# Timing of the copy-back of transposed hidden blocks in the feed-forward token products

A Trainium2 kernel in Tile, reviewed for correctness before it was run.

## The reference

~~~python
import jax, jax.numpy as jnp
from jax import lax
import numpy as np
D_MODEL = 1024
BATCH = 1
SEQ = 512
DEPTH = 2
MEM_LEN = 256
HEAD_DIM = 64
N_SB_HEADS = 8
N_FOX_HEADS = 8
N_MEM_HEADS = 4
MEM_HEAD_DIM = 128
SB_W = N_SB_HEADS * HEAD_DIM
FOX_W = N_FOX_HEADS * HEAD_DIM
MEM_W = N_MEM_HEADS * MEM_HEAD_DIM
N_BRANCH = 3
IN_W = 3 * SB_W + 3 * FOX_W + N_FOX_HEADS + MEM_W
D_FF = ((8 * D_MODEL // 3 + 127) // 128) * 128
Q_BLOCK = 128
RMS_EPS = 1e-6
kernel_name = 'hybrid_sb_fox_mem_macaron'
def _rmsnorm(t, g):
    t32 = t.astype(jnp.float32)
    t32 = t32 * lax.rsqrt(jnp.mean(t32 * t32, axis=-1, keepdims=True) + RMS_EPS)
    return t32.astype(t.dtype) * g
def _swiglu(t, w_gate, w_up, w_down):
    return (jax.nn.silu(t @ w_gate) * (t @ w_up)) @ w_down
def _split_heads(t, n_heads):
    b, s, _ = t.shape
    return t.reshape(b, s, n_heads, -1).transpose(0, 2, 1, 3)
def _merge_heads(t):
    b, h, s, d = t.shape
    return t.transpose(0, 2, 1, 3).reshape(b, s, h * d)
def _query_blocks(t):
    b, h, s = t.shape[:3]
    t = t.reshape((b, h, s // Q_BLOCK, Q_BLOCK) + t.shape[3:])
    return jnp.moveaxis(t, 2, 0)
def _unblock(o):
    nb, b, h, blk, d = o.shape
    return jnp.moveaxis(o, 0, 2).reshape(b, h, nb * blk, d)
def _stick_breaking_attention(q, k, v):
    b, h, s_len, d = q.shape
    scale = d ** -0.5
    key_pos = jnp.arange(s_len)
    def block(args):
        qb, i = args
        z = jnp.einsum('bhqd,bhkd->bhqk', qb, k).astype(jnp.float32) * scale
        q_pos = i * Q_BLOCK + jnp.arange(Q_BLOCK)
        mask = key_pos[None, :] < q_pos[:, None]
        log_beta = jax.nn.log_sigmoid(z)
        log_not = jnp.where(mask, log_beta - z, 0.0)
        log_between = lax.cumsum(log_not, axis=3, reverse=True) - log_not
        w = jnp.where(mask, jnp.exp(log_beta + log_between), 0.0)
        return jnp.einsum('bhqk,bhkd->bhqd', w.astype(v.dtype), v)
    out = lax.map(block, (_query_blocks(q), jnp.arange(s_len // Q_BLOCK)))
    return _unblock(out)
def _forgetting_attention(q, k, v, log_f):
    b, h, s_len, d = q.shape
    scale = d ** -0.5
    key_pos = jnp.arange(s_len)
    c = lax.cumsum(log_f.astype(jnp.float32), axis=2)
    neg = jnp.finfo(jnp.float32).min
    def block(args):
        qb, cb, i = args
        z = jnp.einsum('bhqd,bhkd->bhqk', qb, k).astype(jnp.float32) * scale
        z = z + cb[..., :, None] - c[..., None, :]
        q_pos = i * Q_BLOCK + jnp.arange(Q_BLOCK)
        mask = key_pos[None, :] <= q_pos[:, None]
        p = jax.nn.softmax(jnp.where(mask, z, neg), axis=-1)
        return jnp.einsum('bhqk,bhkd->bhqd', p.astype(v.dtype), v)
    out = lax.map(block, (_query_blocks(q), _query_blocks(c), jnp.arange(s_len // Q_BLOCK)))
    return _unblock(out)
def _memory_attention(q, k, v):
    z = jnp.einsum('bhqd,bhkd->bhqk', q, k).astype(jnp.float32) * (q.shape[-1] ** -0.5)
    p = jax.nn.softmax(z, axis=-1)
    return jnp.einsum('bhqk,bhkd->bhqd', p.astype(v.dtype), v)
def setup_inputs(seed: int = 0) -> dict:
    key = jax.random.key(seed)
    ks = jax.random.split(key, 32)
    L = DEPTH
    def w(k, shape, fan_in):
        return jax.random.normal(k, shape, jnp.float32) * (fan_in ** -0.5)
    def gain(k, shape):
        return 1.0 + 0.05 * jax.random.normal(k, shape, jnp.float32)
    return {
        'x': jax.random.normal(ks[0], (BATCH, SEQ, D_MODEL), jnp.float32),
        'mem': jax.random.normal(ks[1], (BATCH, MEM_LEN, D_MODEL), jnp.float32),
        'ffn1_pre_g': gain(ks[2], (L, D_MODEL)),
        'ffn1_post_g': gain(ks[3], (L, D_MODEL)),
        'ffn1_w_gate': w(ks[4], (L, D_MODEL, D_FF), D_MODEL),
        'ffn1_w_up': w(ks[5], (L, D_MODEL, D_FF), D_MODEL),
        'ffn1_w_down': w(ks[6], (L, D_FF, D_MODEL), D_FF),
        'mix_pre_g': gain(ks[7], (L, D_MODEL)),
        'mix_post_g': gain(ks[8], (L, D_MODEL)),
        'w_in': w(ks[9], (L, D_MODEL, IN_W), D_MODEL),
        'b_forget': 2.0 + 0.5 * jax.random.normal(ks[10], (L, N_FOX_HEADS), jnp.float32),
        'mem_norm_g': gain(ks[11], (D_MODEL,)),
        'w_mem_kv': w(ks[12], (L, D_MODEL, 2 * MEM_W), D_MODEL),
        'w_gate': w(ks[13], (L, D_MODEL, N_BRANCH * D_MODEL), D_MODEL),
        'b_gate': 0.02 * jax.random.normal(ks[14], (L, N_BRANCH * D_MODEL), jnp.float32),
        'w_br_sb': w(ks[15], (L, SB_W, D_MODEL), SB_W),
        'w_br_fox': w(ks[16], (L, FOX_W, D_MODEL), FOX_W),
        'w_br_mem': w(ks[17], (L, MEM_W, D_MODEL), MEM_W),
        'w_out': w(ks[18], (L, D_MODEL, D_MODEL), D_MODEL),
        'ffn2_pre_g': gain(ks[19], (L, D_MODEL)),
        'ffn2_post_g': gain(ks[20], (L, D_MODEL)),
        'ffn2_w_gate': w(ks[21], (L, D_MODEL, D_FF), D_MODEL),
        'ffn2_w_up': w(ks[22], (L, D_MODEL, D_FF), D_MODEL),
        'ffn2_w_down': w(ks[23], (L, D_FF, D_MODEL), D_FF),
    }
def reference(x, mem, ffn1_pre_g, ffn1_post_g, ffn1_w_gate, ffn1_w_up, ffn1_w_down,
              mix_pre_g, mix_post_g, w_in, b_forget, mem_norm_g, w_mem_kv, w_gate, b_gate,
              w_br_sb, w_br_fox, w_br_mem, w_out,
              ffn2_pre_g, ffn2_post_g, ffn2_w_gate, ffn2_w_up, ffn2_w_down):
    mem_n = _rmsnorm(mem, mem_norm_g)
    split_at = np.cumsum([SB_W, SB_W, SB_W, FOX_W, FOX_W, FOX_W, N_FOX_HEADS])
    h = x
    for l in range(DEPTH):
        f = _swiglu(_rmsnorm(h, ffn1_pre_g[l]), ffn1_w_gate[l], ffn1_w_up[l], ffn1_w_down[l])
        h = h + 0.5 * _rmsnorm(f, ffn1_post_g[l])
        u = _rmsnorm(h, mix_pre_g[l])
        proj = u @ w_in[l]
        q_sb, k_sb, v_sb, q_fx, k_fx, v_fx, f_logit, q_mem = jnp.split(proj, split_at, axis=-1)
        o_sb = _stick_breaking_attention(_split_heads(q_sb, N_SB_HEADS), _split_heads(k_sb, N_SB_HEADS),
                                         _split_heads(v_sb, N_SB_HEADS))
        log_f = jax.nn.log_sigmoid((f_logit + b_forget[l]).astype(jnp.float32)).transpose(0, 2, 1)
        o_fx = _forgetting_attention(_split_heads(q_fx, N_FOX_HEADS), _split_heads(k_fx, N_FOX_HEADS),
                                     _split_heads(v_fx, N_FOX_HEADS), log_f)
        k_mem, v_mem = jnp.split(mem_n @ w_mem_kv[l], 2, axis=-1)
        o_mem = _memory_attention(_split_heads(q_mem, N_MEM_HEADS), _split_heads(k_mem, N_MEM_HEADS),
                                  _split_heads(v_mem, N_MEM_HEADS))
        g_sb, g_fx, g_mem = jnp.split(jax.nn.sigmoid(u @ w_gate[l] + b_gate[l]), N_BRANCH, axis=-1)
        merged = (g_sb * (_merge_heads(o_sb) @ w_br_sb[l])
                  + g_fx * (_merge_heads(o_fx) @ w_br_fox[l])
                  + g_mem * (_merge_heads(o_mem) @ w_br_mem[l]))
        h = h + _rmsnorm(merged @ w_out[l], mix_post_g[l])
        f = _swiglu(_rmsnorm(h, ffn2_pre_g[l]), ffn2_w_gate[l], ffn2_w_up[l], ffn2_w_down[l])
        h = h + 0.5 * _rmsnorm(f, ffn2_post_g[l])
    return h
_drawn_inputs = setup_inputs
def setup_inputs(seed=0):
    import zlib
    import numpy as np
    out = dict(_drawn_inputs(seed))
    spreads = {}
    factors = {'mem_norm_g': 5.854, 'b_gate': 7.169}
    for name, (base, spread) in spreads.items():
        noise = np.random.default_rng([zlib.crc32(name.encode()), seed]).standard_normal(out[name].shape)
        drawn = base * np.exp(spread * noise) if base else spread * noise
        out[name] = __import__('jax').numpy.asarray(drawn.astype(out[name].dtype))
    for name, factor in factors.items():
        out[name] = (out[name] * factor).astype(out[name].dtype)
    return out
~~~

## The kernel before

This version passed the check below.

Parts that the change does not touch are left out, as marked.

~~~python
import itertools
from contextlib import ExitStack, contextmanager
import concourse.bass as bass
import concourse.tile as tile
from concourse import mybir
from concourse.masks import make_identity
from concourse._compat import with_exitstack
F32 = mybir.dt.float32
F32R = mybir.dt.float32r
BF16 = mybir.dt.bfloat16
U16 = mybir.dt.uint16
AF = mybir.ActivationFunctionType
ALU = mybir.AluOpType
AX = mybir.AxisListType
PSUM = bass.MemoryType.PSUM
P = 128
EPS = 1e-6
@with_exitstack
def kernel_body(
    ctx: ExitStack,
    tc: tile.TileContext,
    x: bass.AP,
# ... lines 23 to 46 left out
):
    nc = tc.nc
    _, S, D = x.shape
    M = mem.shape[1]
    L = w_in.shape[0]
    NT = S // P
    ND = D // P
    MT = M // P
    HD = 64
    NP = 4
    NH = 8
    HEAD_ROWS = ((slice(0, HD), slice(HD, P), 0), (slice(HD, P), slice(0, HD), 1))
    NMH = 4
    NF = 22
    FC = 8
    NC = 2
    TRI = (0, 512, 896, 1152)
    TRIW = 1280
    QLO = (0, 128, 256, 256)
    cst = ctx.enter_context(tc.tile_pool(name="cst", bufs=1))
    sb = ctx.enter_context(tc.tile_pool(name="sb", bufs=1))
    ps = ctx.enter_context(tc.tile_pool(name="ps", bufs=1, space=PSUM))
    nc.scalar.preload_act_table_set("natural_log_exp_and_others")
    ident = cst.tile([P, P], F32, name="ident")
    make_identity(nc, ident)
    ident16 = cst.tile([P, P], BF16, name="ident16")
    eps_t = cst.tile([P, 1], F32, name="eps_t")
    nc.vector.memset(eps_t[:], D * EPS)
    one_t = cst.tile([P, 1], F32, name="one_t")
    nc.vector.memset(one_t[:], 1.0)
    causal16 = cst.tile([P, P], BF16, name="causal16")
    sel = cst.tile([104, NH], F32, name="sel")
    def tmp(name):
        return sb.tile([P, S], F32, tag="f32t", bufs=5, name=name)
    BUFS = {"u": 2, "v": 6, "q": 2, "k": 2, "o": 8, "tri": 2, "raw": 2, "rs": 1, "cs": 1, "wh": 4, "wl": 4, "f": 4}
    def stile(shape, tag, name, dt=F32R):
        return sb.tile(shape, dt, tag=tag, bufs=BUFS[tag], name=name)
    def blk(tag, name):
        return stile([P, 2, S], tag, name)
    def pbank(tag, name):
        return ps.tile([P, S], F32, tag=tag, bufs=4, name=name)
    gain_srcs = (ffn1_pre_g, ffn1_post_g, mix_pre_g, mix_post_g, ffn2_pre_g, ffn2_post_g)
    memg = cst.tile([P, ND], F32, name="memg")
    nbgate = cst.tile([P, L, 3 * ND], F32, name="nbgate")
    bgate = cst.tile([P, L, 3 * ND], F32, name="bgate")
    bfor = cst.tile([NH, L], F32, name="bfor")
# ... lines 93 to 124 left out
    def in_order(*engines):
# ... lines 126 to 131 left out
        for e in engines:
            prev = next((i for i in reversed(traced[:at]) if i.engine == e.engine), None)
            for i in traced[at:]:
                if i.engine == e.engine:
                    if prev is not None:
                        tc.add_manual_dep(i, prev.name, nosync, reason="in_order")
                    prev = i
    HALVES = (slice(0, S // 2), slice(S // 2, S))
    FULL = slice(0, S)
    def split(h_ap, l_ap, src, scale=None, later=False):
# ... lines 142 to 147 left out
        if later:
            return make
        both.append(make())
        if Q.pinned:
            for ins in both:
# ... lines 153 to 179 left out
    PE_US = 1 / 2370.0
# ... lines 181 to 213 left out
    class BlockUnit(Unit):
        BLOCKS = ((0, 0), (1, 0), (0, 0), (1, 1), (1, 1), (0, 0), (1, 0))
# ... lines 216 to 266 left out
    RINGS = {"raw": BUFS["raw"], "o": 0, "v": 0}
    class Queue:
        AHEAD = 4
# ... lines 270 to 275 left out
        def add(self, units, run, ready=None):
            self.jobs.append((units, run, ready))
            return len(self.jobs)
        def step(self, limit):
# ... lines 280 to 330 left out
        def spawn(self, chain):
            self.chains.append([self.t, chain])
        def weave(self, chain, limit, must=0):
            self.chains, self.t = [], 0.0
# ... lines 335 to 353 left out
    Q = Queue()
    hT = []
    hsave = nc.dram_tensor("hsave", (NT, P, D), F32, kind="Internal").ap()
    gsave = [nc.dram_tensor(f"gsave{l}", (ND, P, S), F32, kind="Internal").ap() for l in range(L)]
    HF = (slice(0, S), slice(S, D))
    FULL_D = slice(0, D)
# ... lines 360 to 362 left out
    RS = -16.0
# ... lines 364 to 375 left out
    class Sub:
# ... lines 377 to 384 left out
        def gains(self, quick=False):
            if quick:
                ones, rows = tmp("ones")[0:1, 0:P], [tmp(f"grow{hf}")[0:1] for hf in range(2)]
                nc.vector.memset(ones, 1.0)
                i, l = self.g_pre
                for row, c in zip(rows, HF):
                    nc.sync.dma_start(row, gain_srcs[i][l:l + 1, c])
                self.gq = stile([P, D], self.tag, "gq" + self.name, F32)
                self.spread = [pbank("mm", f"gq{self.name}_{hf}") for hf in range(2)]
                for pt, row in zip(self.spread, rows):
                    tc.keep_in_program_order(nc.tensor.matmul(pt[:], ones, row, start=True, stop=True))
            if self.g_post is not None:
                self.gp = gain_row(*self.g_post, self.tag, "gp" + self.name)
            if self.g_pre is not None and not quick:
                self.gq = gain_row(*self.g_pre, self.tag, "gq" + self.name)
            self.sf, self.sh = ([sb.tile([P, 6], F32, tag="ns" + x, bufs=NT, name=f"n{x}{self.name}_{t}")
# ... lines 401 to 411 left out
            self.squared(src, self.sf[t], hf, sq[:])
            self.scaled(self.fs[t][:, HF[hf]], src, hf)
        def residual(self, t):
            r = rstd(self.sf[t], 0, 1)
            f, h = self.fs[t], hT[t]
            if self.g_pre is None:
                for c in HF:
                    nc.vector.scalar_tensor_tensor(h[:, c], f[:, c], r, h[:, c], ALU.mult, ALU.add)
                    nc.sync.dma_start(out[0, t * P:(t + 1) * P, c], h[:, c])
            else:
                nc.vector.scalar_tensor_tensor(h[:], f[:], r, h[:], ALU.mult, ALU.add)
                self.squared(h[:], self.sh[t], 0, f[:])
        def normed(self, t, parts=(FULL_D,)):
            r = rstd(self.sh[t], 0)
            for c in parts:
                nc.vector.scalar_tensor_tensor(self.fs[t][:, c], hT[t][:, c], r, self.gq[:, c], ALU.mult, ALU.mult)
        def turned(self, t):
            self.alloc()
            ts_ = slice(t * P, (t + 1) * P)
            for hf in range(2):
                pt = pbank("z", f"ut{self.name}_{t}_{hf}")
                for e in range(4):
                    d = 4 * hf + e
                    nc.tensor.transpose(pt[:, e * P:(e + 1) * P], self.fs[t][:, d * P:(d + 1) * P], ident[:])
                split(self.us[hf][:, :, 0, ts_], self.us[hf][:, :, 1, ts_],
                      pt[:].rearrange("p (e q) -> p e q", e=4), scale=RS)
            self.done.add(t)
        def chain(self, t):
            self.residual(t)
            if self.g_pre is not None:
                yield ("wait", W_H)
                self.normed(t)
                yield ("wait", W_U[t] + self.slack)
                self.turned(t)
                yield ("pe", 0.9)
    W_H, W_U = 4.8, (8.0, 7.0, 6.5, 6.5)
    NG = 2
    ORDER = (0, 2, 1, 3, 4, 5, 6)
    SUM = (0, 1, 2, 0, 2, 0, 0)
    TO = ((0, 0), (0, 0), (1, 1), (0, 1), (0, 1), (1, 1), (1, 0))
    park = [nc.dram_tensor(f"park{i}", (NT, P, D), F32, kind="Internal").ap() for i in range(2 * L)]
    def ffn(l, src, wg, wu, wd, dst, name, spare, parked, plan, aside=None):
        hid, st = {}, {}
        hr, turns = {}, []
        f0 = NC * FC
        tags = ["q"] * 2 + ["o"] * 4
        act = lambda k, c=FULL: quad_act(src.us)(k, c)
        def hidden_rows(i):
            if i not in hr:
                hr[i] = stile([P, FC // 2, S], ("k", "tri")[i // 2], f"hr{name}_{i}", F32)
            return hr[i]
        def hidden(f, pg, pu):
            s = tmp(f"s{name}_{f}")
            nc.scalar.activation(s[:], pg[:], AF.Silu)
            if f < f0:
                nc.vector.tensor_tensor(hidden_rows(2 * f // FC)[:, f % (FC // 2)], pu[:], s[:], ALU.mult)
                return
            nc.vector.tensor_tensor(s[:], pu[:], s[:], ALU.mult)
            hid[f] = blk(tags[f - f0], f"hid{name}_{f}")
            split(hid[f][:, 0], hid[f][:, 1], s[:])
            if f == NF - 1:
                tc.keep_in_program_order(nc.scalar.preload_act_table_set("natural_log_exp_and_others"))
        def halved(f, ug, uu, half):
            if half == 0:
                st["p"] = [pbank("mm", f"p{x}{name}_{f + m}") for x in "gu" for m in range(2)]
            else:
                leave()
                Q.hold, Q.pinned = False, True
                Q.load_ahead()
                Q.pinned = False
            c = HALVES[half]
            for uns, pts in ((ug, st["p"][:2]), (uu, st["p"][2:])):
                for low in (False, True):
                    for un in uns:
                        for k, (m, pt) in itertools.product(range(un.nk), enumerate(pts)):
                            kk, cols = un.k0 + k, slice(m * P, (m + 1) * P)
                            wh, wl = un.h[:, k, cols], un.l[:, k, cols]
                            ah, al = act(kk, c)
                            if low:
                                nc.tensor.matmul(pt[:, c], wh, al, start=False, stop=False, skip_group_check=True)
                                nc.tensor.matmul(pt[:, c], wl, ah, start=False, stop=kk == ND - 1, skip_group_check=True)
                            else:
                                nc.tensor.matmul(pt[:, c], wh, ah, start=kk == 0 and half == 0, stop=False, skip_group_check=True)
                            yield (1 + low) * S // 2 * PE_US
            if half == 1:
                for m in range(2):
                    hidden(f + m, st["p"][m], st["p"][2 + m])
        def leave():
            if parked is not None:
                for t in range(NT):
                    nc.sync.dma_start(parked[t], hT[t][:])
            RINGS["o"] = 4
            Q.fetch_ahead()
        def back():
            RINGS["o"], RINGS["v"] = 0, 2
            new_h(f"f{name}")
            for t in range(NT):
                if parked is not None:
                    nc.sync.dma_start(hT[t][:], parked[t])
                else:
                    nc.sync.dma_start(hT[t][:], x[0, t * P:(t + 1) * P, :])
        def gates(f, ug, ms=range(2)):
            if ms[0] == 0:
                st[f] = [pbank("mm", f"pg{name}_{f + m}") for m in range(2)]
            for m in ms:
                yield from gemm(st[f][m][:], ug, m, act)
        def ups(f, uu, ms=range(2)):
            for m in ms:
                pu = pbank("mm", f"pu{name}_{f + m}")
                yield from gemm(pu[:], uu, m, act)
                hidden(f + m, st[f][m], pu)
        def block(i, j, part):
            return src.us[j][:, :, part, HALVES[i]]
        def sums():
            whole = lambda nm: stile([P, 4, S // 2], "f", nm + name, F32)[:]
            tt = nc.vector.tensor_tensor
            def fp32(i, j):
                t = whole(f"x{i}{j}")
                tt(t, block(i, j, 0).bitcast(F32), block(i, j, 1).bitcast(F32), ALU.add)
                return t
            def pair(n, t):
                h, l = (stile([P, 4, S // 2], "o" if n == 4 else "v", f"u{x}{name}_{n}")[:] for x in "hl")
                split(h, l, t)
                st["u", n] = h, l
            x21 = fp32(1, 0)
            yield
            s = fp32(1, 1)
            yield
            tt(s, x21, s, ALU.add)
            yield
            pair(2, s)
            x11 = fp32(0, 0)
            yield "S1"
            tt(s, s, x11, ALU.subtract)
            pair(3, s)
            yield "S2"
            tt(x11, x11, x21, ALU.subtract)
            tt(s, block(0, 1, 0).bitcast(F32), s, ALU.subtract)
            yield "S3"
            tt(s, s, block(0, 1, 1).bitcast(F32), ALU.add)
            pair(4, s)
            yield "S4"
            pair(5, x11)
        def beside(gen, steps, every):
            for i, us_ in enumerate(gen):
                if i % every == every - 1:
                    next(steps, None)
                yield us_
        def in_product(n):
            if n in (0, 1, 6):
                i, j = ((0, 0), (0, 1), None, None, None, None, (1, 1))[n]
                return [block(i, j, part) for part in range(2)]
            return st["u", n]
        def token_product(ci, up, n, uns):
            nm = f"{name}{'gu'[up]}_{ci}_{n}"
            if n in (0, 1, 2):
                st["c", ci, up, n] = [pbank("z" if n == 0 else "mm", f"pw{nm}_{e}") for e in range(2)]
            if n == 1:
                for e in range(2):
                    nc.scalar.copy(st["c", ci, up, 1][e][:], st["c", ci, up, 0][e][:])
            if n == 0:
                if not up:
                    st["s", ci] = {}
            pts = st["c", ci, up, SUM[n]]
            h, l = in_product(n)
            opens, ends = n in (0, 2), n in (1, 4, 6)
            for un in uns:
                for e in range(2):
                    c = slice(e * P, (e + 1) * P)
                    for k in range(un.nk):
                        kk = un.k0 + k
                        mm3(pts[e][:], h[:, kk, c], l[:, kk, c], un.h[:, k], un.l[:, k], opens and kk == 0,
                            ends and kk == ND // 2 - 1, free=True)
                        yield 3 * S * PE_US
                    turn(un.k0 + e)
            if n == 0:
                return
            q = TO[n]
            g = st["s", ci]
            if not up and q not in g:
                g[q] = stile([P, FC // 2, S // 2], "f", f"s{name}_{ci}_{q[0]}{q[1]}", F32)[:]
            g = g[q]
            r = hidden_rows(2 * ci + q[1])[:, :, HALVES[q[0]]] if up else g
            for e in range(2):
                p = pts[e][:].rearrange("p (f q) -> p f q", f=2)
                re, ge = r[:, 2 * e:2 * e + 2], g[:, 2 * e:2 * e + 2]
                if n in (2, 3):
                    nc.scalar.copy(re, p)
                elif n in (4, 5):
                    nc.vector.tensor_tensor(re, re, p, ALU.add)
                elif up:
                    nc.vector.tensor_tensor(ge, p, ge, ALU.mult)
                else:
                    nc.scalar.activation(re, p, AF.Silu)
            if n in (4, 5):
                if up:
                    nc.vector.tensor_tensor(g, r, g, ALU.mult)
                else:
                    nc.scalar.activation(r, r, AF.Silu)
            if up and n in (1, 4, 5, 6):
                turns.append([nm, g, (2 * ci + q[1], q[0]), n in (1, 5), 0, None])
        def turn(kk):
            for one in turns:
                nm, g, (row, i), own, age, planes = one
                if kk == 1 and age == 0:
                    one[5] = planes = ([stile([P, 2, 2 * S], "rs", "tr" + nm, U16)[:, h] for h in range(2)] if own else
                                       [tmp(f"tr{nm}_{h}")[:].bitcast(U16) for h in range(2)])
                    words = g.rearrange("p f q -> p (f q)").bitcast(U16)
                    for h, plane in enumerate(planes):
                        part = tmp(f"th{nm}_{h}")[:].bitcast(U16)
                        nc.scalar.copy(part, words[:, h::2])
                        nc.sync.dma_start_transpose(plane.rearrange("p (r q) -> p r q", q=P), part)
                if kk in (0, 1) and age == 2:
                    r = hidden_rows(row)[:].bitcast(U16)
                    nc.scalar.copy(r[:, :, i * S + kk:(i + 1) * S:2].rearrange("p f (e q) -> p e f q", e=2),
                                   planes[kk].rearrange("p (e f q) -> p e f q", e=2, q=P))
                if kk == ND // 2 - 1:
                    one[4] += 1
            turns[:] = [one for one in turns if one[4] < 3]
        def token_products(ci, up):
            w, nm = (wu if up else wg)[l, :, ci * FC * P:(ci + 1) * FC * P], f"{'gu'[up]}{name}_{ci}"
            keep = Keep(lambda k0: stile([P, 2, S], "o", f"t{nm}_{k0}", F32)[:])
            places, had = itertools.cycle(("raw", "o", "o")), {}
            for n in ORDER:
                uns = [BlockUnit(n, w, ND // 2, k, 2, S, keep, f"{nm}_{n}_{k}", n in (2, 4) or next(places))
                       for k in range(0, ND // 2, 2)]
                if n in (2, 4):
                    for un, of in zip(uns, had[n - 2 + (n == 4)]):
                        un.inherits(of)
                had[n] = uns
                run = lambda n=n, uns=uns: token_product(ci, up, n, uns)
                early = ci == 0 and not up and n in ORDER[:4]
                yield uns, (lambda run=run: beside(run(), itertools.islice(st["some"], 1), 2)) if early else run
        def down_from(t, hf, pt):
            nc.scalar.copy(pt, dst.fs[t][:, HF[hf]])
        def first_factor(ci, n):
            a = lambda i, j: hr[2 * ci + j][:, :, HALVES[i]]
            nm = f"{name}_{ci}_{n}"
            h, l = (stile([P, FC // 2, S // 2], "v", f"a{x}{nm}")[:] for x in "hl")
            if n == 2:
                st["s", ci] = stile([P, FC // 2, S // 2], "v", f"as{nm}", F32)[:]
            s = st.get(("s", ci))
            if n == 2:
                nc.vector.tensor_tensor(s, a(1, 0), a(1, 1), ALU.add)
            elif n == 3:
                nc.vector.tensor_tensor(s, s, a(0, 0), ALU.subtract)
            elif n == 4:
                nc.vector.tensor_tensor(s, a(0, 1), s, ALU.subtract)
            elif n == 5:
                nc.vector.tensor_tensor(s, a(0, 0), a(1, 0), ALU.subtract)
            src = (a(0, 0), a(0, 1), s, s, s, s, a(1, 1))[n]
            split(h, l, src)
            st["a", ci, n] = h, l
        DOWN = [(ci, n) for ns in ((0,), (1,), (2,), (3, 4), (5,), (6,)) for ci in range(NC) for n in ns]
        def product(at, uns):
            ci, n = DOWN[at]
            first, last = ci == 0, ci == NC - 1
            if at == 0:
                RINGS["o"] = 2
                dst.begin()
            if at + 1 < len(DOWN):
                first_factor(*DOWN[at + 1])
            if first and n in (0, 2):
                st["b", SUM[n]] = [pbank("z", f"pd{name}_{n}_{e}") for e in range(2)]
            pts = st["b", SUM[n]]
            h, l = st.pop(("a", ci, n))
            opens, ends = first and n in (0, 2), last and n in (1, 4, 6)
            for un in uns:
                for e in range(2):
                    c = slice(e * P, (e + 1) * P)
                    for k in range(un.nk):
                        kk = un.k0 + k
                        mm3(pts[e][:], h[:, kk, c], l[:, kk, c], un.h[:, k], un.l[:, k], opens and kk == 0,
                            ends and kk == FC // 2 - 1, free=True)
                        yield 3 * S * PE_US
                    turn(un.k0 + e)
            if not last:
                return
            if n == 0:
                st["b", 1] = [pbank("z", f"pd{name}_1_{e}") for e in range(2)]
                for e in range(2):
                    nc.scalar.copy(st["b", 1][e][:], pts[e][:])
                return
            i, hf = TO[n]
            for e in range(2):
                f = dst.fs[2 * i + e][:, HF[hf]]
                if n in (4, 5):
                    nc.vector.tensor_tensor(f, f, pts[e][:], ALU.add)
                else:
                    nc.scalar.copy(f, pts[e][:])
        def products():
            keep = [Keep(lambda k0, ci=ci: stile([P, 2, S], "o", f"bt{name}_{ci}_{k0}", F32)[:]) for ci in range(NC)]
            had = {}
            for at, (ci, n) in enumerate(DOWN):
                w = wd[l, ci * FC * P:(ci + 1) * FC * P]
                uns = [BlockUnit(n, w, FC // 2, k, 2, S, keep[ci], f"d{name}_{ci}_{n}_{k}", ("raw", "o")[k // 2])
                       for k in range(0, FC // 2, 2)]
                if n == 4:
                    for un, of in zip(uns, had[ci, 3]):
                        un.inherits(of)
                had[ci, n] = uns
                yield uns, (lambda at=at, uns=uns: product(at, uns))
        marks, made = {}, {}
        def plain(f):
            ug = wpair(wg[l], ND, f * P, f"g{name}_{f}")
            uu = wpair(wu[l], ND, f * P, f"u{name}_{f}")
            return ug, uu
        def first_pair():
            ug, uu = plain(f0)
            some = st["some"] = sums()
            marks["early"] = ug + uu
            for un, place in zip(ug + uu, ("tri", "tri", (spare, spare), (spare, spare))):
                un.tags = place
            Q.add(ug + uu, lambda: halved(f0, ug, uu, 0), src.ready((0, 1)))
            Q.add([], lambda: beside(halved(f0, ug, uu, 1), itertools.islice(some, 4), 12), src.ready(range(NT)))
            marks["first"] = len(Q.jobs)
        def queue(what):
            kind, n = what[0], what[1]
            if kind in "gu":
                if n not in made:
                    made[n] = plain(n)
                ms = (what[2],) if what[-1] in (0, 1) and len(what) == 3 else range(2)
                uns = made[n][kind == "u"]
                run = (lambda: gates(n, uns, ms)) if kind == "g" else (lambda: ups(n, uns, ms))
                Q.add(uns if ms[0] == 0 else [], run)
            elif kind == "a":
                Q.add([], lambda: iter(first_factor(n, 0) or ()))
            elif kind == "m":
                if name == "a0":
                    Q.add([], mem_stats)
            else:
                if what not in made:
                    made[what] = products() if kind == "d" else token_products(n, kind == "U")
                for one in made[what]:
                    Q.add(*one)
                    break
        first_pair()
        for what in plan:
            queue(what)
        for what in made.values():
            assert isinstance(what, tuple) or not list(what)
        if name == "a0":
            Q.add([], vectors)
        hact = lambda k, c=FULL: (hid[f0 + k][:, 0, c], hid[f0 + k][:, 1, c])
        down(wd[l, f0 * P:], NF - f0, hact, f"d{name}", dst, marks, back, down_from, aside)
        return marks
    def down(w, ktiles, act, name, dst, marks, before, begun=None, aside=None):
        PAIRS = ((0, 1), (2, 3))
        def tiles(uns, hf, ts, done=None):
            pts = [pbank("mm", f"p{name}_{hf}_{t}") for t in ts]
            if begun is not None:
                for t, pt in zip(ts, pts):
                    begun(t, hf, pt[:])
            for un in uns:
                for k in range(un.nk):
                    kk = un.k0 + k
                    for t, pt in zip(ts, pts):
                        ah, al = act(kk, slice(t * P, (t + 1) * P))
                        mm3(pt[:], ah, al, un.h[:, k], un.l[:, k], kk == 0 and begun is None, kk == ktiles - 1,
                            free=begun is not None)
                        yield 3 * S * PE_US
                if done is not None:
                    done()
            for t, pt in zip(ts, pts):
                dst.result(t, hf, pt[:])
        def late(uns, hf, t):
            Q.hold = True
            ends = t == NT - 1 and not marks["next"][0]
            yield from tiles(uns, hf, (t,), (lambda: Q.load_next(1)) if ends else None)
            Q.spawn(dst.chain(t))
            if ends:
                Q.hold = False
        uns = [[Unit(w, k, 2, hf * S, S, f"{name}_{i}_{k}") for k in range(0, ktiles, 2)] for i, hf in enumerate((0, 1, 0))]
        if begun is not None:
            for un in uns[2]:
                un.place = "v"
        def first():
            for un in uns[1] + marks["next"][0]:
                un.load()
            before()
            dst.gains()
            yield from tiles(uns[0], 0, PAIRS[0])
        def second():
            again = iter(uns[2])
            yield from tiles(uns[1], 1, PAIRS[1], lambda: next(again).load())
        Q.add(uns[0], first)
        if aside is not None:
            Q.add([], aside)
        marks["next"] = [], []
        marks["late"] = Q.add([], lambda: iter(()))
        for t in PAIRS[0]:
            Q.add(uns[1] if t == 0 else [], lambda t=t: late(uns[1], 1, t))
        Q.add(marks["next"][0], second)
        for t in PAIRS[1]:
            marks["end"] = Q.add(uns[2] if t == 2 else marks["next"][1], lambda t=t: late(uns[2], 0, t))
    mem_rstd = cst.tile([P, MT, 2], F32, name="mem_rstd")
    def mem_stats():
        for t in range(MT):
            raw, ss = stile([P, D], "rs", f"mstat_{t}", F32), mem_rstd[:, t]
            nc.sync.dma_start(raw[:], mem[0, t * P:(t + 1) * P, :])
            yield 0.0
            nc.scalar.activation(raw[:], raw[:], AF.Square, accum_out=ss[:, 0:1])
            nc.vector.tensor_scalar(ss[:, 0:1], ss[:, 0:1], 1.0 / D, EPS, ALU.mult, ALU.add)
    def mem_norm(l, mn):
        mn[:] = [stile([P, ND, M], "tri", f"mn{l}_{i}") for i in range(2)]
        raws = []
        for t in range(MT):
            raw = stile([P, D], "v", f"mraw{l}_{t}", F32)
            nc.sync.dma_start(raw[:], mem[0, t * P:(t + 1) * P, :])
            if l == 0:
                ss = mem_rstd[:, t]
                nc.scalar.activation(ss[:, 1:2], ss[:, 0:1], AF.Ln)
                nc.scalar.activation(ss[:, 1:2], ss[:, 1:2], AF.Exp, scale=-0.5)
                nc.vector.tensor_scalar(ss[:, 0:1], ss[:, 0:1], ss[:, 1:2], None, ALU.mult)
                nc.vector.tensor_scalar(ss[:, 0:1], ss[:, 0:1], ss[:, 1:2], None, ALU.mult)
                nc.vector.tensor_scalar(ss[:, 0:1], ss[:, 0:1], -0.5, 1.5, ALU.mult, ALU.add)
                nc.vector.tensor_scalar(ss[:, 1:2], ss[:, 1:2], ss[:, 0:1], None, ALU.mult)
            nc.vector.tensor_scalar(raw[:], raw[:], mem_rstd[:, t, 1:2], None, ALU.mult)
            raws.append(raw)
        yield 0.0
        for i in range(ND // 2):
# ... lines 833 to 844 left out
    def mem_kv(l, mn, ks, vs):
        mact = lambda k: (mn[0][:, k], mn[1][:, k])
        def keys(c, un):
            kt = stile([P, 2, 2, M], "v", f"mk{l}_{c}")
            for m in range(2):
                pt = pbank("mm", f"pmk{l}_{c}_{m}")
                yield from gemm(pt[:, :M], un, m, mact)
                split(kt[:, 0, m], kt[:, 1, m], pt[:, :M])
            ks.append(kt)
        def values(c, un):
            vt = stile([P, 2, MT, 256], "v", f"mv{l}_{c}")
            pt = yield from vproj(un, mact, range(MT), f"pmv{l}_{c}")
            split(vt[:, 0].rearrange("p t c -> p (t c)"), vt[:, 1].rearrange("p t c -> p (t c)"), pt[:])
            vs.append(vt)
        for c in range(2):
            un = wpair(w_mem_kv[l], ND, c * 256, f"mk{l}_{c}")
# ... lines 861 to 909 left out
    CUT = NT * P + P
# ... lines 911 to 918 left out
    def stick_head(q, k, vts, pj, j, cut, ot, name):
        ptile = {}
        for rows in ((3,), (2,), (1, 0)):
# ... lines 922 to 936 left out
            c1 = CUT if len(rows) > 1 else CUT - P
            back, fac = t[:, w - 1::-1], cut[:, c1 - w:c1][:, ::-1]
            nc.vector.tensor_tensor_scan(back, fac, back, 1e30, ALU.mult, ALU.add)
            nc.vector.tensor_tensor(t[:, :w], zr, t[:, :w], ALU.subtract)
            nc.scalar.activation(t[:, :w], t[:, :w], AF.Exp)
# ... lines 942 to 960 left out
    def fox_head(q, k, vts, pj, j, qk, ot, name, ahead):
# ... lines 962 to 967 left out
        for i in reversed(range(NT)):
# ... lines 969 to 974 left out
            st = sb.tile([P, 2], F32, tag="st", bufs=8, name=f"st{name}_{i}")
# ... lines 976 to 989 left out
    def mem_head(q, ks, vs, hd, ot, name, begun):
        scale = P ** -0.5
        pts = []
        for i2 in range(NT // 2):
# ... lines 994 to 1000 left out
            st = sb.tile([P, 4], F32, tag="st4", bufs=4, name=f"st{name}_{i2}")
# ... lines 1002 to 1009 left out
            for e in range(2):
                c = slice(e * M, (e + 1) * M)
                nc.vector.tensor_scalar(p[:, c], p[:, c], st[:, 2 + e:3 + e], None, ALU.mult)
            pts.append(p)
        yield ("pe", 1.3)
        yield ("wait", W_MM0)
# ... lines 1016 to 1038 left out
    W_K = 4.0
    FOX = (2, 3, 0, 1)
# ... lines 1041 to 1058 left out
    def mixing(l, src, ks, vs, rest, dst):
        act = lambda k, c=FULL: quad_act(src.us)(k, c)
        st, marks = {}, {}
        def q_mem(c, un):
            for m in range(2):
# ... lines 1064 to 1067 left out
                split(qm[:, 0], qm[:, 1], pt[:])
                st.setdefault("qm", []).append(qm)
        def v_gates(br, c, un):
            st["fl"] = sb.tile([P, NT, NH], F32, tag="fl", bufs=1, name=f"fl{l}")
            for t in range(NT):
                if t % 2 == 0:
                    vt = stile([P, 4, 4, HD], "v", f"v{l}_{br}_{c}_{t // 2}")
                    st.setdefault(("v", br, c), []).append(vt)
                pt = pbank("mm", f"pv{l}_{br}_{c}_{t}")
                for un1 in un:
# ... lines 1078 to 1086 left out
        def v_half(br, c, un):
            for i in range(NT // 2):
                vt = stile([P, 4, 4, HD], "v", f"v{l}_{br}_{c}_{i}")
                st.setdefault(("v", br, c), []).append(vt)
                pt = yield from vproj(un, act, (2 * i, 2 * i + 1), f"pv{l}_{br}_{c}_{i}")
                split(vt[:, :, 0:4:3, :], vt[:, :, 1:3, :], pt[:].rearrange("p (a e c) -> p a e c", a=4, e=2))
        def proj(key, un, scale):
            nm = f"{key[0]}{l}_{key[1]}_{key[2]}"
            pt = pbank("mm", "p" + nm)
            yield from gemm(pt[:], [un], 0, act)
            if key[0] == "q":
                t = st[key] = blk("q", nm)
                for r, ro, j in HEAD_ROWS:
                    split(t[r, j], t[ro, j], pt[r], scale=scale)
            else:
                twice = key[1] == 0
                t = st[key] = stile([P, 4 if twice else 3, S], "k", nm)
                for r, ro, j in HEAD_ROWS:
                    split(t[r, j], t[r, 2 + j if twice else 2], pt[r])
# ... lines 1106 to 1126 left out
        def merge(br, w_br, dp, apart=False, saved=False):
# ... lines 1128 to 1130 left out
            def sigmoid(m):
                d = 2 * dp + m
                nm = f"{l}_{br}_{d}"
                pg = pbank("mm", "pg" + nm)
                yield from gemm(pg[:], ug, m, act)
                gate[m] = tmp("ga" + nm)
                sigmoid_neg(gate[m][:], pg[:], (l, br * ND + d))
                if saved:
                    nc.sync.dma_start(gsave[l][d], gate.pop(m)[:])
            def run():
# ... lines 1141 to 1147 left out
                for m in range(2):
                    d = 2 * dp + m
                    nm = f"{l}_{br}_{d}"
                    if not apart:
                        yield from sigmoid(m)
                    a = gate[m]
                    pb = pbank("mm", "pb" + nm)
                    yield from gemm(pb[:], ub, m, list_act(st["o", br]))
                    md = st["merged"][d // 2][:, d % 2]
# ... lines 1157 to 1161 left out
                    if br == 1:
                        mt = blk("v" if d < 4 else "qk"[d % 2], f"ms{l}_{d}")
                        split(mt[:, 0], mt[:, 1], md)
                        st["ms"].append(mt)
            if not apart:
                return Q.add(ug + ub, run)
# ... lines 1168 to 1180 left out
        for i, (br, _) in enumerate(heads):
# ... lines 1182 to 1189 left out
            if i in (1, 3):
                fox.append(merge(1, w_br_fox, i // 2, True, True))
        for dp in range(2, ND // 2):
            fox.append(merge(1, w_br_fox, dp, True, True))
        for then in fox:
            then()
# ... lines 1196 to 1261 left out
    LAYERS = range(L)
    kvs = [([], []) for _ in LAYERS]
    subs = [Sub("x", None, (0, 0), False, "k")]
    for l in LAYERS:
        subs.append(Sub(f"a{l}", (1, l), (2, l), True, "k", 4.0))
        subs.append(Sub(f"b{l}", (3, l), (4, l), False, "v"))
        subs.append(Sub(f"c{l}", (5, l), (0, l + 1) if l < L - 1 else None, True, "k"))
    def warm(n):
        for _ in range(n):
# ... lines 1271 to 1340 left out
    PLAN = 6 * [("G", 0)] + [("U", 0), ("G", 0), ("m", 0)] + 5 * [("U", 0)] + [("G", 1), ("U", 0)] + 5 * [("G", 1)]
# ... lines 1342 to 1375 left out
_INS = ['x', 'mem', 'ffn1_pre_g', 'ffn1_post_g', 'ffn1_w_gate', 'ffn1_w_up', 'ffn1_w_down',
# ... lines 1377 to 1379 left out
def kernel(**inputs):
# ... lines 1381 to 1385 left out
    for name in _INS:
        a = _np.ascontiguousarray(inputs[name])
        arrays[f"in_{name}_dram"] = a
        args.append(nc.dram_tensor(f"in_{name}_dram", a.shape, mybir.dt.from_np(a.dtype), kind="ExternalInput").ap())
    args.append(nc.dram_tensor("out_0_dram", (1, 512, 1024), F32, kind="ExternalOutput").ap())
# ... lines 1391 to 1395 left out
~~~

## The change

The up products leave hidden blocks that are transposed by DMA and then copied by ScalarE into the hidden rows. The change gives each pending turn its own delay, so that the copy-back is traced three products after the transposes are issued instead of two. ScalarE is then meant to reach the copy when the DMA has long landed. The last block of the second chunk keeps the shorter delay because the down products need it soon.

~~~diff
--- before.py
+++ after.py
@@ -608,27 +608,27 @@
                     nc.vector.tensor_tensor(g, r, g, ALU.mult)
                 else:
                     nc.scalar.activation(r, r, AF.Silu)
             if up and n in (1, 4, 5, 6):
-                turns.append([nm, g, (2 * ci + q[1], q[0]), n in (1, 5), 0, None])
+                turns.append([nm, g, (2 * ci + q[1], q[0]), n in (1, 5), 0, None, 2 if ci == 1 and n == 6 else 3])
         def turn(kk):
             for one in turns:
-                nm, g, (row, i), own, age, planes = one
+                nm, g, (row, i), own, age, planes, back = one
                 if kk == 1 and age == 0:
                     one[5] = planes = ([stile([P, 2, 2 * S], "rs", "tr" + nm, U16)[:, h] for h in range(2)] if own else
                                        [tmp(f"tr{nm}_{h}")[:].bitcast(U16) for h in range(2)])
                     words = g.rearrange("p f q -> p (f q)").bitcast(U16)
                     for h, plane in enumerate(planes):
                         part = tmp(f"th{nm}_{h}")[:].bitcast(U16)
                         nc.scalar.copy(part, words[:, h::2])
                         nc.sync.dma_start_transpose(plane.rearrange("p (r q) -> p r q", q=P), part)
-                if kk in (0, 1) and age == 2:
+                if kk in (0, 1) and age == back:
                     r = hidden_rows(row)[:].bitcast(U16)
                     nc.scalar.copy(r[:, :, i * S + kk:(i + 1) * S:2].rearrange("p f (e q) -> p e f q", e=2),
                                    planes[kk].rearrange("p (e f q) -> p e f q", e=2, q=P))
                 if kk == ND // 2 - 1:
                     one[4] += 1
-            turns[:] = [one for one in turns if one[4] < 3]
+            turns[:] = [one for one in turns if one[4] <= one[6]]
         def token_products(ci, up):
             w, nm = (wu if up else wg)[l, :, ci * FC * P:(ci + 1) * FC * P], f"{'gu'[up]}{name}_{ci}"
             keep = Keep(lambda k0: stile([P, 2, S], "o", f"t{nm}_{k0}", F32)[:])
             places, had = itertools.cycle(("raw", "o", "o")), {}
~~~

## The check

The check is the build for the chip, then a run in the instruction-level simulator with its race detector on. The run must end, and the outputs must be finite and agree with the reference within bounds. The ways it can end:

A. it passes
B. a data race: two accesses to the same memory (SBUF, PSUM or DRAM) that nothing orders, a PSUM bank conflict among them
C. a semaphore race: a wait that different increments can meet, or an increment or clear that is not ordered with a wait and can change what the wait sees
D. deadlock or hang: instructions wait on each other for ever, whether the build finds the cycle, the simulator stops, or the run times out
E. NaN or inf turns up in an output or on the way
F. wrong values: finite, but they differ from the reference by more than the check allows
G. a read of memory that was never written or still holds another tile's data, or an access out of bounds
H. the build refuses the kernel: no space, an operand or instruction that the hardware rules do not allow, or a check of the builder such as low-precision accumulation
I. the chip stops the program with an error

## The review, before the run

**Bookkeeping.** The record grows to seven fields and the unpack matches. `one[4] <= one[6]` keeps an entry through age `back` and drops it after, which for `back` = 2 equals the old `< 3`. The local name `back` in `turn` does not affect the outer `back()` passed to `down`. Each product calls `turn` with kk = 0, 1, 2, 3, and age rises once per product. Plain `gates` and `ups` jobs never call `turn`.

**Chunk 0, from the visible plan.** The product order is U0:1, 3, 4, 5, G1:0, U0:6, G1:2, 1, 3, 4, 5.
- n=1 is issued in U0:3 and copied in G1:0. Its two planes are two tiles and take the only "rs" slot one after the other. n=5 takes "rs" in G1:0 at kk == 1, but n=1 stands earlier in `turns`, so its last read is traced first. Safe.
- n=4 holds two "f32t" tiles from U0:5 to G1:2 at kk 1. In between, n=5 needs two parts, so four of five slots are used. n=6 allocates in G1:2 after n=4's last copy. Safe.
- n=5 is copied in G1:1 and n=6 in G1:4, long before any down product reads chunk 0.

**Ordering on the machine.** Each copy depends on its DMA transpose through the plane tile, and Tile supplies the semaphores. All these transposes go out from `nc.sync`, so there is one transpose stream. PSUM tags, bank counts and matmul flags are untouched. The numerics are the same operations on the same data, provided the trace order of copies and readers holds.

**Chunk 1 against the down products.** This is the doubtful place. Tile orders a read after a write only when the write is traced first. `product(at)` calls `first_factor(*DOWN[at + 1])` before its first `turn`. With `DOWN` = (0,0), (1,0), (0,1), (1,1), (0,2), (1,2), and so on, three deadlines follow:
- (1,0) is built at the start of d0 and reads row 2, half 0, which n=1 fills.
- (1,1) is built at the start of d2 and reads row 3, half 0, which n=4 fills.
- (1,2) is built at the start of d4 and reads both second halves, which n=6 and n=5 fill.

The end of the plan is not shown. Each transition that is shown puts the next phase's first product between n=5 and n=6: U0:0 before G0:6, then G1:0 before U0:6. Continuing that pattern gives U1:1, 3, 4, 5, d0, U1:6, d1, d2, d3, d4. The "z" banks allow it, with two for U1's sum 0 and two for d0.
- n=6 has ages d1=0, d2=1, d3=2. A delay of 2 just meets d4, while 3 would miss it. The special case fits this order exactly. If all of U1 came before d0, a delay of 3 would land in d3 and need no exception.
- n=4 is copied in d1, before d2. Safe.
- n=5 is copied in d2, before d4. Safe.
- n=1 has ages U1:3=0, U1:4=1, U1:5=2, d0=3. With `back` = 3 the copy is traced inside d0 at kk 0 and 1, after `first_factor(1, 0)` has already read `a(0, 0)`. The old delay placed it in U1:5, one product earlier.

For n=1 the up product writes only `ge`, never `re`. U1:6 also has not run, so nothing has written `hr[2]` at that point. The "tri" tile is read before its first write, so the read finds no slot of its own, old bytes or NaN.

If U1:6 or G1:6 stands between U1:1 and d0 as a fourth product, n=1 lands in time and the version passes. In the order with U1:6 before d0, "f32t" peaks at five: two planes from n=4, then n=6's parts and planes, with part 0 freed for plane 1. That fits.

**Least trust:** `2 if ci == 1 and n == 6 else 3`, because n == 1 of chunk 1 has an equally tight deadline.

Chances: A 0.36, B 0.01, C 0.01, D 0.07, E 0.05, F 0.08, G 0.38, H 0.03, I 0.01.

Forecast: G

## The result

The version read memory that it had not written, or went out of bounds.

~~~text
RuntimeError: Attempt to read data for sbuf tensor hra0_2_1533 (id: 245) accessed memory that's potentially conflicting with
  - w_ga0_16_4_177 (line 83, id: 41)
~~~

## The repair

A later version passed the same check. Against the failing version:

~~~diff
--- before.py
+++ after.py
@@ -603,19 +603,19 @@
                     nc.vector.tensor_tensor(ge, p, ge, ALU.mult)
                 else:
                     nc.scalar.activation(re, p, AF.Silu)
             if n in (4, 5):
                 if up:
                     nc.vector.tensor_tensor(g, r, g, ALU.mult)
                 else:
                     nc.scalar.activation(r, r, AF.Silu)
             if up and n in (1, 4, 5, 6):
-                turns.append([nm, g, (2 * ci + q[1], q[0]), n in (1, 5), 0, None, 2 if ci == 1 and n == 6 else 3])
+                turns.append([nm, g, (2 * ci + q[1], q[0]), n in (1, 5), 0, None, 2 if ci == 1 and n in (1, 6) else 3])
         def turn(kk):
             for one in turns:
                 nm, g, (row, i), own, age, planes, back = one
                 if kk == 1 and age == 0:
                     one[5] = planes = ([stile([P, 2, 2 * S], "rs", "tr" + nm, U16)[:, h] for h in range(2)] if own else
                                        [tmp(f"tr{nm}_{h}")[:].bitcast(U16) for h in range(2)])
                     words = g.rearrange("p f q -> p (f q)").bitcast(U16)
                     for h, plane in enumerate(planes):
                         part = tmp(f"th{nm}_{h}")[:].bitcast(U16)
~~~

## Why

**The fault.** The change makes 3 the default delay for copying a transposed block back into the hidden rows:

`turns.append([nm, g, (2 * ci + q[1], q[0]), n in (1, 5), 0, None, 2 if ci == 1 and n == 6 else 3])`

Only n = 6 of chunk 1 keeps 2. The n = 1 block of chunk 1 has an equally tight deadline and gets 3.

**Who writes row 2.** For ci = 1, n = 1, `TO[1]` is (0, 0), so the target is `hidden_rows(2)`, first half. That call only creates the tile. In an up product n = 1 and n = 6 write `ge`, not `re`. So row 2 receives data only from the `nc.scalar.copy(r[...], ...)` in `turn`. Row 3 differs: n = 2 and n = 3 already write `re` there.

**When the copy is traced.** The entry is appended at the end of U1:1, and its age rises once per product that calls `turn`. By `ORDER`, the next up products are n = 3, 4, 5, at ages 0, 1 and 2 if no gate product stands between them. A delay of 2 puts the copy in U1:5. A delay of 3 puts it in the product after that.

**Who reads row 2.** `product(at)` calls `first_factor(*DOWN[at + 1])` before its matmul loop and so before its first `turn`. At `at == 0` this is `first_factor(1, 0)`, which splits `a(0, 0)`, that is `hr[2]`, first half. If the fourth product after U1:1 is this down product, the split is traced ahead of the copy at kk 0 and 1 of the same product. The read then precedes every write of the tile.

**The message.** `hra0_2_1533` fits `f"hr{name}_{i}"` with name `a0` and i = 2, which is row 2, in tag "tri". `w_ga0_16_4_177` fits the gate weights of `plain(f0)`, with f0 = 16. `first_pair` sends its first two units to "tri", which has two slots. The read therefore met bytes that still counted as that weight tile's.

**The repair.** `n in (1, 6)` gives n = 1 of chunk 1 the delay 2 again. Its copy is traced one product earlier, before `first_factor(1, 0)`, so the read has a writer to wait for. This cures the fault; it does not silence the check. It is the only line that differs. The later version passes with delay 3 still on chunk 0 and on n = 4 and 5 of chunk 1, so those delays are not at fault. Nor are the seventh field, the unpacking or `one[4] <= one[6]`.

**Not settled.** The end of the plan is left out. A failure at delay 3 and a pass at delay 2 imply exactly three turning products between U1:1 and the read, if the reader is the call in the first down product. That U1:6 follows that product is inferred from the pattern of the earlier phases and from the n = 6 exception. The message names no reading instruction.

## On a chip

Harm is to be expected: the split for chunk 1's first down factor would take whatever bytes lie in the slot, such as old gate weights, and the down sums would be wrong without an error. Nothing would make the split wait for a copy that is traced after it. This rests on the code; no chip run is shown.

## The review in hindsight

The review named the cause and the letter. The deciding step was "With `back` = 3 the copy is traced inside d0 at kk 0 and 1, after `first_factor(1, 0)` has already read `a(0, 0)`." The second step told G from wrong values: "the up product writes only `ge`, never `re`". It shows that row 2 had no earlier writer, so the read met an unwritten tile rather than stale hidden values.

The order of d0 and U1:6 had to be inferred, because the end of the plan is left out. The review had stronger evidence for it than its chances show. It noted that with all of U1 before d0 a delay of 3 "would land in d3 and need no exception". The exception for n = 6 therefore points to U1:6 coming after d0, and that same order makes n = 1 late unless another turning product, such as G1:6, stands between U1:1 and d0. A at 0.36, almost level with G, undervalued that step.

## What to carry to other kernels

When a deferred write is moved one step later in the traced code, list every deferred item with its first reader and count the steps between them for each. A special case for one item is a hint that its neighbours may share the deadline. Check also whether the deferred write is the tile's first: if it is, a reader traced ahead of it reads a tile that has never been written. Tile's automatic ordering did not prevent that here.
